# A change to a kernel

A Trainium2 kernel in Tile. Each change is traced through the code before it is run; then its result is given, and at the end why.

## The inputs

From the reference program:

~~~python
D_MODEL = 1024
BATCH = 1
SEQ = 1024
DEPTH = 2
GRID_W = 64
HEAD_DIM = 64
BLOCK = 128
A_HEADS = 8
A_KV = 2
B_HEADS = 8
B_KV = 2
WINDOW = 128
C_HEADS = 16
NA_ROWS = 8
NA_COLS = 16
MEM_LEN = 256
M_HEADS = 4
M_HEAD_DIM = 128
MEM_W = M_HEADS * M_HEAD_DIM
REL_BUCKETS = 32
REL_MAX_DIST = 128
ROPE_THETA = 10000.0
EPS = 1e-6
MIX_EVEN = A_HEADS * HEAD_DIM + B_HEADS * HEAD_DIM + MEM_W
MIX_ODD = C_HEADS * HEAD_DIM + MEM_W
SPLIT_EVEN = [A_HEADS * HEAD_DIM, A_KV * HEAD_DIM, A_KV * HEAD_DIM,
              B_HEADS * HEAD_DIM, B_KV * HEAD_DIM, B_KV * HEAD_DIM,
              MEM_W, MIX_EVEN]
SPLIT_ODD = [C_HEADS * HEAD_DIM, C_HEADS * HEAD_DIM, C_HEADS * HEAD_DIM,
             MEM_W, MIX_ODD]
IN_EVEN = sum(SPLIT_EVEN)
IN_ODD = sum(SPLIT_ODD)
N_EVEN = (DEPTH + 1) // 2
N_ODD = DEPTH // 2
kernel_name = "hybrid_grid_encoder_block"
_drawn_inputs = setup_inputs
def setup_inputs(seed: int = 0) -> dict:
    key = jax.random.key(seed)
    ks = jax.random.split(key, 16)
    f32 = jnp.float32
    nrm = lambda k, shp: jax.random.normal(k, shp, dtype=f32)
    return {
        "x": nrm(ks[0], (BATCH, SEQ, D_MODEL)),
        "mem": nrm(ks[1], (BATCH, MEM_LEN, D_MODEL)),
        "norm_gain": 1.0 + 0.05 * nrm(ks[2], (DEPTH, D_MODEL)),
        "mem_norm_gain": 1.0 + 0.05 * nrm(ks[3], (D_MODEL,)),
        "w_in_even": nrm(ks[4], (N_EVEN, D_MODEL, IN_EVEN)) * D_MODEL ** -0.5,
        "w_out_even": nrm(ks[5], (N_EVEN, MIX_EVEN, D_MODEL)) * MIX_EVEN ** -0.5,
        "q_norm_a": 1.0 + 0.05 * nrm(ks[6], (N_EVEN, HEAD_DIM)),
        "k_norm_a": 1.0 + 0.05 * nrm(ks[7], (N_EVEN, HEAD_DIM)),
        "sink_b": 0.5 * nrm(ks[8], (N_EVEN, B_HEADS)),
        "rel_bias": 0.5 * nrm(ks[9], (REL_BUCKETS, B_HEADS)),
        "w_in_odd": nrm(ks[10], (N_ODD, D_MODEL, IN_ODD)) * D_MODEL ** -0.5,
        "w_out_odd": nrm(ks[11], (N_ODD, MIX_ODD, D_MODEL)) * MIX_ODD ** -0.5,
        "rpb_c": 0.5 * nrm(ks[12], (N_ODD, C_HEADS, 2 * NA_ROWS - 1, 2 * NA_COLS - 1)),
        "w_mem_kv": nrm(ks[13], (DEPTH, D_MODEL, 2 * MEM_W)) * D_MODEL ** -0.5,
        "final_norm_gain": 1.0 + 0.05 * nrm(ks[14], (D_MODEL,)),
    }
def setup_inputs(seed=0):
    import zlib
    import numpy as np
    out = dict(_drawn_inputs(seed))
    spreads = {}
    factors = {'norm_gain': 5.645,
     'mem_norm_gain': 8.0,
     'q_norm_a': 8.0,
     'k_norm_a': 8.0,
     'sink_b': 8.0,
     'rel_bias': 3.356}
    for name, (base, spread) in spreads.items():
        noise = np.random.default_rng([zlib.crc32(name.encode()), seed]).standard_normal(out[name].shape)
        drawn = base * np.exp(spread * noise) if base else spread * noise
        out[name] = __import__('jax').numpy.asarray(drawn.astype(out[name].dtype))
    for name, factor in factors.items():
        out[name] = (out[name] * factor).astype(out[name].dtype)
    return out
~~~

## The kernel

This version passes the check below. Parts that the changes do not touch are left out, as marked.

~~~python
from collections import deque
from contextlib import ExitStack, contextmanager, nullcontext
import concourse.bass as bass
import concourse.tile as tile
import numpy as np
from concourse import mybir
F32 = mybir.dt.float32
F32R = mybir.dt.float32r
I32 = mybir.dt.int32
AF = mybir.ActivationFunctionType
OP = mybir.AluOpType
AX = mybir.AxisListType
PSUM = bass.MemoryType.PSUM
DRAM = bass.MemoryType.DRAM
T = 1024
D = 1024
KT = 8
MEM = 256
# ... lines 19 to 25 stand in the diff
    "prep": dict(w=40),
    "l0": dict(sink=300, score=20, exp=60, part=150, close=120),
    "out0": dict(w=300),
    "front": dict(w=100, norm=300, sink=20, evict=500),
    "l1": dict(first=300, sink=300, evict=300, exp=200, flip=-20, part=200, pv=-60, close=60),
    "out1": dict(sink=150),
}
ROWS = (8, 9, 10, 11, 0, 1, 2, 3, 4, 5, 6, 7)
OUT = (dict(y=(("q", "q", "k", "k", "va"), ("q", "q", "k", "k", "v"), ("H",) * 6, ("H",) * 6, ("q", "q", "k", "k", "va"),
               ("q", "q", "k", "k", "v"), ("q", "q", "k", "k", "va")),
            c=(("P", "P"), ("P", "P"), ("P", "P"), ("yb", "yb"))),
       dict(y=(("P", "P", "q", "q", "v"), ("k", "k", "k", "k", "q", "q"), ("H",) * 6, ("H",) * 6, ("P", "P", "q", "q", "v"),
               ("k", "k", "k", "k", "q", "q"), ("H",) * 6),
            c=(("H", "H"), ("H", "H"), ("mk", "sg"), ("yb", "yb"))))
# ... lines 40 to 45 left out
class Trunk:
    def __init__(self, tc, io):
        self.tc = tc
        self.nc = tc.nc
        self.io = io
# ... lines 51 to 55 left out
        self.later, self.waiting, self.copies = None, deque(), deque([], 8)
        self.pe, self.ready, self.due = self.nc.tensor, {}, 0
    def ahead(self, kind):
        n = self.offset.get(kind)
        return self.tc.high_priority(n) if n else nullcontext()
# ... lines 61 to 63 left out
    def st(self, tag, shape, dtype=F32, bufs=None, pool=None):
        tag = self.alias.get(tag, tag)
        pool = pool or self.pools.get(tag) or self.ph
        return pool.tile(list(shape), dtype, name=self.name(tag), tag=tag, bufs=bufs or self.bufs.get(tag, 1))
    def ps(self, tag, shape=(128, 512)):
        return self.pp.tile(list(shape), F32, name=self.name(tag), tag="p_" + tag, bufs=self.bufs["p_" + tag])
# ... lines 70 to 72 left out
    def phase(self, name, wsplit, side="left", **bufs):
        self.bufs = bufs
        self.wsplit = wsplit
        self.offset = AHEAD[name]
        with self.tc.tile_pool(name=name, bufs=1, reuse_waits="tile", side=side) as self.ph, \
                self.tc.tile_pool(name=name + "_ps", bufs=1, space=PSUM, reuse_waits="tile") as self.pp:
            yield
    def copy(self, out, in_, scale=1.0):
        return self.nc.scalar.activation(out, in_, AF.Copy, scale=scale)
# ... lines 82 to 84 left out
    def flip(self, outs_ins):
        for o, i in outs_ins:
            self.turned = self.fence = self.pe.transpose(o, i, self.ident)
# ... lines 88 to 108 left out
    def project(self, w, nts, moving, cols, sinks, units=tuple(range(KT // UNIT)), acc=None, now=None):
        nc = self.nc
        acc = acc or [[self.ps("pj") for _ in cols] for _ in nts]
        now = now or units
# ... lines 113 to 126 left out
    def tokens(self, w, nt, sink, natural=False):
# ... lines 128 to 133 left out
        cols = [(0, 512), (512, 512)]
        steps = self.token_steps(w, nt, moving, cols, sink)
# ... lines 136 to 140 left out
    def put_off(self):
        self.later = deque()
        yield
        self.waiting += self.later
        self.later = None
    def lazily(self, call, then=lambda r: None):
        def run():
            self.later = deque()
            r = call()
            steps, self.later = self.later, None
            for t in steps:
                yield from t
            then(r)
        self.waiting.append(run())
    def pull(self, n=None):
        while self.waiting and n != 0:
            with self.tc.issue_after(self.fence.ins) if n else nullcontext():
                if next(self.waiting[0], self) is self:
                    self.waiting.popleft()
                elif n:
                    n -= 1
    def units(self, w, nt):
        return [self.wunit(w[nt, :, u * UNIT * 128:(u + 1) * UNIT * 128]) for u in range(KT // UNIT)]
    def token_steps(self, w, nt, moving, cols, sink):
        ws = self.ready.pop(nt, None) or self.units(w, nt)
        for c, n in cols:
            a = self.ps("pj")
            for kt in range(KT):
                h, l = ws[kt // UNIT]
                mh, ml = moving(kt, c, n)
                with self.ahead("proj"):
                    for i, (s, m) in enumerate(((h, mh), (h, ml), (l, mh))):
                        self.pe.matmul(a[:, :n], s[:, kt % UNIT, :], m, start=(kt == 0 and i == 0),
                                         stop=(kt == KT - 1 and i == 2))
                if kt < KT - 1:
                    yield 3 * n
            with self.ahead("sink"):
                sink(a, c, n)
            yield 3 * n
# ... lines 180 to 186 left out
        for _ in range(3):
# ... lines 188 to 192 left out
        acc = None
# ... lines 194 to 201 left out
    def rstd_cols(self, parts, count, nb, rsqrt=None):
        nc = self.nc
        ss = self.ps("pv")
# ... lines 205 to 211 left out
    def rows_of(self, cols, nb, bank="tr"):
# ... lines 213 to 222 left out
        vt = self.st("vt", [128, 512])
# ... lines 224 to 235 left out
    def q_pair(self, w, nt, natural=False):
        nc = self.nc
        q0, q1 = (self.st("q", [128, T], F32R) for _ in range(2))
        def sink(p, c, n):
            a, b = (self.columns(t, c, n, natural) for t in (q0, q1))
            if natural:
                vt = self.st("vt", [128, 512])
                nc.vector.scalar_tensor_tensor(vt, p, 0.125, self.rows[:, c:c + n], op0=OP.mult, op1=OP.mult)
                vt = vt.rearrange("p (b r c) -> p b r c", r=16, c=8)
                self.copy(a[0:64], vt[0:64])
                self.copy(b[64:128], vt[64:128])
                nc.vector.tensor_tensor(a[64:128], vt[0:64], a[0:64], op=OP.subtract)
                nc.vector.tensor_tensor(b[0:64], vt[64:128], b[64:128], op=OP.subtract)
                return
            self.copy(a[0:64], p[0:64], 0.125)
            self.copy(b[64:128], p[64:128], 0.125)
            nc.vector.scalar_tensor_tensor(a[64:128], p[0:64], 0.125, a[0:64], op0=OP.mult, op1=OP.subtract)
            nc.vector.scalar_tensor_tensor(b[0:64], p[64:128], 0.125, b[64:128], op0=OP.mult, op1=OP.subtract)
        self.tokens(w, nt, sink)
# ... lines 255 to 262 stand in the diff
            for i in range(2):
                s = slice(64 * i, 64 * i + 64)
                h, l = (self.columns(t[i], c, n, natural) for t in (kh, kl))
                self.copy(h[s], p[s])
                nc.vector.tensor_tensor(l[s], p[s], h[s], op=OP.subtract)
            if c + n < T:
                return
            for i in range(2):
                s, o = slice(64 * i, 64 * i + 64), slice(64 - 64 * i, 128 - 64 * i)
# ... lines 272 to 278 stand in the diff
        return v
    def v_sink(self, natural):
        nc = self.nc
        v = self.st("v", [128, 8, 2, 128], F32R)
        def sink(p, c, n):
            vt = self.with_rstd(p, c, n, natural)
            if vt is p:
                vt = self.st("vt", [128, 512])
                self.copy(vt, p)
            q = self.ps("pj")
            self.flip((q[:, b * 128:(b + 1) * 128], vt[:, b * 128:(b + 1) * 128]) for b in range(4))
            o = v[:, c // 128:c // 128 + 4, :, :]
            qv = q.rearrange("p (b h d) -> p b h d", b=4, h=2)
            self.copy(o[:, :, :, 0:64], qv)
            nc.vector.tensor_tensor(o[:, :, :, 64:128], qv, o[:, :, :, 0:64], op=OP.subtract)
        return sink, v
    def values_of_two(self, w, vd, tag, bank, out, pieces=1, low=None):
# ... lines 296 to 308 left out
        for b in range(0, 8, 2):
# ... lines 310 to 327 left out
            yield 3072
    def gate(self, w, nt, tag="sg"):
        nc = self.nc
        sg = self.st(tag, [128, T])
        def sink(p, c, n):
            p = self.with_rstd(p, c, n)
            nc.scalar.activation(sg[:, c:c + n], p[:, :n], AF.Tanh, scale=0.5)
# ... lines 335 to 340 stand in the diff
        two = lambda t: t.rearrange("p (a n) -> p a n", a=2)
        with self.ahead("gate"):
            nc.vector.tensor_tensor(y, y, sg, op=OP.mult)
            if other is None:
                nc.gpsimd.tensor_tensor(sg[:, first], y[:, first], y[:, second], op=OP.subtract)
                h, l = sg.bitcast(F32R)[:, second], y.bitcast(F32R)[:, second]
                self.copy(h, y[:, second])
# ... lines 348 to 358 left out
    def gated_rows(self, sg, nt, y, yd):
        k = ROWS.index(nt)
        self.gated(sg, y, yd[k], yd[k - 6] if k >= 6 else None)
    def p_parts(self, tr, n):
        nc = self.nc
        ph = self.st("ph", [128, 512], F32R)
        pl = self.st("pl", [128, 512], F32R)
        with self.ahead("part"):
            self.copies.append(self.copy(ph[:, :n], tr[:, :n]))
            nc.vector.tensor_tensor(pl[:, :n], tr[:, :n], ph[:, :n], op=OP.subtract)
        return ph[:, :n], pl[:, :n]
# ... lines 370 to 399 left out
        ps = [self.ps("pj") for _ in range(2)]
        for kt in range(KT):
# ... lines 402 to 417 left out
    def mem_q(self, w, nt, tag="q"):
# ... lines 419 to 423 left out
        def sink(p, c, n):
            self.split(qh[:, c:c + n], ql[:, c:c + n], p[:, :n])
# ... lines 426 to 430 left out
        kh, kl = kv[:, 0, :], kv[:, 1, :]
# ... lines 432 to 454 left out
            o = self.ps("pv")
# ... lines 456 to 462 left out
    def mem_norm(self, pt, st, i=0, nb=4):
# ... lines 464 to 467 left out
    def mem_flips(self, pt, c):
        tr = self.ps("tr")
        with self.ahead("flip"):
            self.flip((tr[:, b * 128:(b + 1) * 128], pt[:, b, c * 128:(c + 1) * 128]) for b in range(4))
        return self.p_parts(tr, 512)
    def mem_pv(self, o, kv, c, parts):
        vh, vl = (kv[:, i, :].rearrange("p (c d) -> p c d", c=2)[:, c, :] for i in (2, 3))
        ph, pl = parts
# ... lines 476 to 482 stand in the diff
        nc.sync.dma_start(bias, self.io["band"][h0:h0 + 2].rearrange("h p k -> p h k"))
        for g in range(4):
            st = self.tiny(24)
            nm, sm, es, r, d = (st[:, 4 * j:4 * j + 4] for j in range(1, 6))
            pts = []
            o = self.ps("pv")
            ov = o.rearrange("p (h b q) -> p h b q", h=2, b=2)
            spans = []
            for b in range(2):
                blk = 2 * g + b
                lo, hi = max(0, blk - 1), min(8, blk + 2)
# ... lines 494 to 508 left out
            with self.ahead("exp"):
# ... lines 510 to 513 left out
                for b in range(2):
                    n = spans[b][2]
                    for i in range(2):
                        j = 2 * b + i
                        nc.scalar.activation(pts[b][:, i, :n], pts[b][:, i, :n], AF.Exp, bias=nm[:, j:j + 1],
                                             accum_out=sm[:, j:j + 1])
                nc.vector.tensor_tensor(r, sm, es, op=OP.add)
                nc.vector.reciprocal(r, r)
                for b in range(2):
# ... lines 523 to 531 stand in the diff
                tr = self.ps("tr")
                with self.ahead("flip"):
                    self.flip((tr[:, e * 256 + i * 128:e * 256 + (i + 1) * 128],
                               pts[b][:, i, (c - spans[b][0]) * 128:(c - spans[b][0] + 1) * 128])
                              for e, (b, c) in enumerate(two) for i in range(2))
                parts = self.p_parts(tr, 256 * len(two))
                self.pull(pulls)
# ... lines 539 to 554 left out
        nc, io = self.nc, self.io
# ... lines 556 to 582 left out
        part = self.st("xp", [128, 4, 2])[:, :n]
# ... lines 584 to 588 left out
        nc.vector.tensor_reduce(v, part, axis=AX.X, op=OP.add)
# ... lines 590 to 619 left out
        for kt in range(KT):
# ... lines 621 to 632 left out
        cg, sg = tables
# ... lines 634 to 659 left out
        p = self.ps("tr")[:, :n * 128]
# ... lines 661 to 698 left out
        nc, tc, io = self.nc, self.tc, self.io
        def quarter(q, parts, kps=range(4)):
# ... lines 701 to 729 left out
        units = []
# ... lines 731 to 767 left out
    def load(self, tag, src, shape=(128, T)):
        t = self.st(tag, shape, F32R)
        self.nc.sync.dma_start(t.bitcast(F32), src)
        return t
    def global_pair(self, qs, ks, v, kv, y, side):
        nc = self.nc
        kh, kl = ks
        pts = {}
        def scores(i, g, b):
            qb = qs[i][:, (2 * g + b) * 128:(2 * g + b + 1) * 128]
            s = self.ps("sa", (128, T))
            with self.ahead("score"):
                for c in range(0, T, 512):
                    nc.tensor.matmul(s[:, c:c + 512], qb, kh[:, c:c + 512], start=True, stop=False)
                    self.fence = nc.tensor.matmul(s[:, c:c + 512], qb, kl[:, c:c + 512], start=False, stop=True)
            st = self.tiny()
            pt = self.st("P", [128, T])
            with self.ahead("exp"):
                nc.vector.tensor_reduce(st[:, 0:1], s, axis=AX.X, op=OP.max, negate=True)
                nc.scalar.activation(pt, s, AF.Exp, bias=st[:, 0:1], accum_out=st[:, 1:2])
                nc.vector.reciprocal(st[:, 2:3], st[:, 1:2])
                self.normal = nc.gpsimd.tensor_scalar(pt, pt, st[:, 2:3], 0.5, op0=OP.mult, op1=OP.mult)
            pts[i, g, b] = pt
        todo = [(i, g, b) for i in range(2) for g in range(4) for b in range(2)]
        for _ in range(2):
            scores(*todo.pop(0))
            self.pull(4)
        for i in range(2):
            for g in range(4):
# ... lines 797 to 799 left out
                o = self.ps("pv")
                for c in range(0, 8, 2):
                    if c in (0, 4) and todo:
                        scores(*todo.pop(0))
                    tr = self.ps("tr")
# ... lines 805 to 809 left out
                    with self.ahead("pv"):
                        for k in range(2):
                            for part in parts:
                                nc.tensor.matmul(o[:, :256], v[:, c + k, kv, :], part[:, k * 256:(k + 1) * 256],
                                                 start=(c + k == 0 and part is parts[0]),
                                                 stop=(c + k == 7 and part is parts[1]))
                bt = self.st("bt", [64, 512])
                with self.ahead("close"):
                    self.copy(bt[:, :256], o[64:128, :256])
                    nc.vector.tensor_tensor(y[64 * i:64 * i + 64, g * 256:(g + 1) * 256], o[0:64, :256], bt[:, :256],
                                            op=OP.add)
    def near_bias(self, h):
# ... lines 822 to 892 stand in the diff
            if tag in ("v", "va"):
                t = self.st(tag, [128, 2, 2, 512], dtype)
                tiles += [t[:, 0], t[:, 1]]
            elif tag == "H":
                tiles.append(self.st(tag, [128, 2, 512], dtype, 16, self.hp))
# ... lines 898 to 900 left out
    def y_parts(self, yd, tags, kind):
        nc = self.nc
        parts = []
# ... lines 904 to 920 left out
        ready = deque()
        def load(i, u):
            t = self.st(tag, [128, 4, n])
            ts = [t[:, 0:2, :], t[:, 2:4, :]]
            for t, nt in zip(ts, (4 + i, i)):
                nc.sync.dma_start(t, w[nt].rearrange("p (j n) -> p j n", j=2)[:, :, u * n:u * n + n])
            ready.append((sd[i][:, :, u * n:u * n + n], ts))
# ... lines 928 to 951 left out
    def begin_out(self, w, first, banks, n=1):
        nc = self.nc
        for i in range(n):
            p = self.ps("pj")
            banks.append(p)
            for u in range(2):
                with self.ahead("w"):
                    raw = self.st("wraw", [128, UNIT * 128], pool=self.base, bufs=4)[:, :384]
                    nc.sync.dma_start(raw, w[i][:, u * 384:u * 384 + 384])
# ... lines 961 to 969 stand in the diff
        cut = [slice(u * 384, u * 384 + 384) for u in range(2)]
        def weights(i, kind):
            src = sd[i][:, "3124".index(kind[1]), :] if kind[0] == "s" else w[i if kind[1] == "1" else 4 + i][:, 768 * (kind[2] == "2"):]
# ... lines 973 to 977 left out
        def product(y, bank, ws, start, cols=slice(0, 512), ks=range(6)):
# ... lines 979 to 997 left out
        at = lambda c, i: c[i // 2][:, i % 2, :]
# ... lines 999 to 1035 left out
        fence = None
# ... lines 1037 to 1068 left out
        at = [xs[k // 2][:, k % 2, :] for k in range(KT)]
# ... lines 1070 to 1072 left out
        ss, rows = [self.ps("pv")[:, :2] for _ in range(2)], {}
# ... lines 1074 to 1108 left out
        cols = [slice(256 * h, 256 * h + 256) for h in range(2)]
# ... lines 1110 to 1120 left out
        first = root(0)
# ... lines 1122 to 1135 left out
    def front(self, w, pairs, order, values, plan, x1, squares, dests):
# ... lines 1137 to 1190 left out
        def end(nt, c, p, e=v):
            kind, dst = dests(nt)
            c = slice(512 * c, 512 * c + 512)
            if kind == "gate":
                t = self.st("vt", [128, 512])
                nc.scalar.activation(t, p, AF.Tanh, scale=0.5)
                e.scalar_tensor_tensor(p, t, 1.0, p, op0=OP.add, op1=OP.mult)
                nc.sync.dma_start(dst[:, c], p)
                return
            o = self.st("yb", [128, 2, 512], F32R)
            if kind == "mem":
# ... lines 1202 to 1213 stand in the diff
            with self.ahead("evict" if tag == "wq" else "sink"):
                c = self.st(tag, [128, 512])
                self.copy(c, z)
                e.tensor_tensor(c, c, x, op=OP.add)
# ... lines 1218 to 1236 left out
        first = [self.st("wq", [128, 512])] + raw(0)
        steps = operands()
        xs, parts = {}, deque()
        todo = deque((k, i) for k in "xz" for i in range(plan.count(k)))
        todo = deque((k, plan[:i].count(k)) for i, k in enumerate(plan) if k in "xz")
# ... lines 1242 to 1250 left out
        begun = 0
# ... lines 1252 to 1271 left out
                        z = self.ps(("pv", "tr")[j % 2])
# ... lines 1273 to 1322 left out
    def build(self):
        nc, tc, io = self.nc, self.tc, self.io
        with ExitStack() as ctx:
            E = ctx.enter_context
            self.dr = E(tc.tile_pool(name="dr", bufs=1, space=DRAM))
# ... lines 1328 to 1348 left out
            qd = self.dr.tile([4, 2, 128, T], F32, name="qa")
# ... lines 1350 to 1353 left out
            early = qk.enter_context(tc.tile_pool(name="qk", bufs=1, reuse_waits="tile"))
# ... lines 1355 to 1364 left out
            with self.phase("prep", ("act", "dve"), "right", p_pj=5, p_tr=3, rp=2, so=4, x=6, xt=3, rt1=2, rt2=1, rqn=1,
                            rss=3, ah=4, al=4, xv=3, xp=2, q=4, k=4):
                self.pools = {"q": early}
                with tc.tile_pool(name="start", bufs=1, reuse_waits="tile", side="right") as self.xp:
                    mq = self.project_a(qa, ka, va, qd, mem_h, kvd)
            mid = E(ExitStack())
            shared = mid.enter_context(tc.tile_pool(name="mid", bufs=1, reuse_waits="tile", side="right"))
            with self.phase("l0", ("pool", "pool"), q=4, k=4, mk=1, va=1, v=1, P=6, ph=3, pl=3, sg=2, yb=2, bt=1, vt=1, bias=1,
                            p_sa=2, p_tr=2, p_pv=1, p_pj=1):
# ... lines 1374 to 1380 stand in the diff
                def done(xs, sums, c0, n):
                    x1.extend(xs)
                    if c0 == 0:
                        new_h()
                    for kt in range(KT):
                        nc.sync.dma_start(x1d[kt][:, c0:c0 + n], xs[kt // 2][:, kt % 2, :])
# ... lines 1387 to 1398 left out
                tr = [self.ps("tr") for _ in range(2)]
                x = begun + [sa[0][:, 0, :], sa[1][:, 0, :], tr[1]]
                y = [tr[0], self.ps("pv"), sa[0][:, 1, :], sa[1][:, 1, :]]
                self.out_project(io["w_oe"], sd[0], yd[0], io["xT"], done, OUT[0], (x, y), first, 1)
            qk.close()
            gd, mqd, qd = dram(12, "g"), dram(4, "mq", (2, 128, T)), dram(8, "qc", (2, 128, T))
            with self.phase("front", ("act", "dve"), t1=8, t2=8, t3=8, t4=8, wq=8, vt=2, P=6, yb=2, p_x=5, p_y=1, p_pv=1, p_tr=1):
                self.pools = {"P": shared, "yb": shared}
                def dests(nt):
# ... lines 1408 to 1422 stand in the diff
                        x = xs[kt // 2][:, kt % 2, :]
                        nc.gpsimd.tensor_scalar(x, x, gains[kt], 1.0, op0=OP.mult, op1=OP.mult)
                    yield
                    y = self.rstd_cols(sums, len(sums), n // 128, self.inv_sqrt)
                    yield
# ... lines 1428 to 1430 left out
                    for p in (0, 1, 2, 3):
# ... lines 1432 to 1437 left out
                                nc.vector.scalar_tensor_tensor(o, o, gains[2 * p + i], rows, op0=OP.mult, op1=OP.mult)
                        nc.sync.dma_start(io["out"][2 * p:2 * p + 2, :, c0:c0 + n].rearrange("k p t -> p k t"), x)
                self.offset = AHEAD["out1"]
# ... lines 1441 to 1452 stand in the diff
            if j:
                qa = [self.load("q", qd[j][i]) for i in range(2)]
            with self.put_off():
                sg = [self.gate(w, E_G + k) for k in (j, 8 + j)]
                if j < 3:
                    next_mq = self.mem_q(w, E_QM + j + 1, tag=("v", "q")[j % 2])
                else:
                    qb = self.q_pair(w, E_QB, True)
            self.global_pair(qa, ka[kv], va, kv, y, side)
            self.gated_rows(sg[0], j, y, yd)
            if j == 3:
                kb = self.k_pair(w, E_KB, True)
# ... lines 1465 to 1471 left out
        for j in range(4):
            y = self.st("yb", [128, T])
            with self.put_off():
                if j < 3:
                    next_qb = self.q_pair(w, E_QB + j + 1, True)
                if j < 2:
                    sg = self.gate(w, E_G + 4 + j)
            if j == 3:
                first = self.y_parts(yd, OUT[0]["y"][0], "y11")
                begun = []
                self.lazily(lambda: self.gate(w, E_G + 6), lambda sg: self.gated_rows(sg, 6, y6, yd))
# ... lines 1483 to 1489 stand in the diff
            elif j == 2:
                y6, sgs = y, []
# ... lines 1492 to 1531 stand in the diff
            while self.due > 0:
                n = next(todo, None)
                if n is None:
                    return
                self.due -= n
        fill(16 * 1536)
        def scores(n):
            kh, kl = (kvm[n // 2][:, e, :] for e in range(2))
            q = qs.popleft()
            pt, st = self.st("P", [128, 4, MEM]), self.tiny()
            for i in range(0, 4, 2):
# ... lines 1543 to 1549 left out
                with self.ahead("exp"):
                    nc.vector.tensor_reduce(st[:, i:i + 2], s.rearrange("p (b k) -> p b k", b=2), axis=AX.X, op=OP.max,
                                            negate=True)
                    for b in range(2):
                        nc.scalar.activation(pt[:, i + b, :], s[:, b * MEM:(b + 1) * MEM], AF.Exp,
                                             bias=st[:, i + b:i + b + 1], accum_out=st[:, 8 + i + b:9 + i + b])
                    self.mem_norm(pt, st, i, 2)
                fill(SLOT)
# ... lines 1558 to 1563 stand in the diff
            h, g = divmod(n, 2)
            if g == 0:
                y = self.st("yb", [128, T])
                if h < 3:
                    with self.ahead("first"):
                        kvm[h + 1] = self.load("k", kvd[h + 1], (128, 4, MEM))
            now, pt = pt, scores(n + 1) if n < 7 else None
            o = self.ps("pv")
            for c in range(2):
                parts = self.mem_flips(now, c)
                fill(SLOT)
                self.mem_pv(o, kvm[h], c, parts)
            with self.ahead("close"):
# ... lines 1577 to 1623 stand in the diff
    t = np.arange(T).reshape(16, 8, 8)
    return t.transpose(1, 0, 2).reshape(-1)
def _constants():
# ... lines 1627 to 1659 left out
    d["w_oo"] = _tiles(rows(a["w_out_odd"][0]))
# ... lines 1661 to 1676 left out
    at = np.zeros((128, 5, 128), np.int64)
# ... lines 1678 to 1684 left out
    we = a["w_in_even"][0]
# ... lines 1686 to 1695 left out
    io = {k: nc.dram_tensor(k, v.shape, mybir.dt.from_np(v.dtype), kind="ExternalInput").ap() for k, v in arrays.items()}
# ... lines 1697 to 1704 left out
~~~

## The check

Each version is built for the chip and then run in the instruction-level simulator with its race detector on. The run must end, and the outputs must be finite and agree with the reference within bounds. A version can fail by a data race, a semaphore race, a deadlock, NaN or inf, wrong values, a read of memory that it has not written, or a refusal by the build. The simulator fills memory that was never written with NaN and refuses most reads of bytes that still belong to an earlier tile. Tile gives a tile its slot at its first write; tiles of one tag take their slots in the order in which the code first writes them, while other ready work may be reordered; a deadlock over slots is found when the kernel is built. The race detector takes semaphore waits and drains, with what follows from them, as order. Queue order serves between TensorE's matmuls and transposes, except in the row-tile case below; on another engine it does not order a compute instruction's write after an earlier compute instruction's read, whatever the distance. It also counts as data races, when nothing orders them, two engines on one PSUM bank and 32-partition quadrant, reads included; two matmuls from different row tiles of one tiling mode into one bank and quadrant; and two Pool instructions in which different Q7 cores both read or both write the same 16 partitions, the cores being counted from each operand's start partition. A wait on an engine's compute instruction covers its earlier compute instructions. Most reads of SBUF or PSUM bytes last written under another tensor's name are refused, padding included.

## Change 1, to the kernel above

~~~diff
--- before.py
+++ after.py
@@ -19,7 +19,9 @@
 EPS = 1e-6
 NEG = -1e30
 UNIT = 4
-SLOT = 5800
+SLOT = 5500
+STEP = 2020
+SIDE = (2, 2, 2, 2)
 E_QA, E_KA, E_VA, E_QB, E_KB, E_VB, E_QM, E_G = 0, 4, 5, 6, 10, 11, 12, 16
 O_Q, O_K, O_V, O_QM, O_G = 0, 8, 16, 24, 28
 AHEAD = {
@@ -255,8 +257,11 @@
         return q0, q1
     def k_pair(self, w, nt, natural=False):
         nc = self.nc
-        kh, kl = zip(*[[self.st("k", [128, T], F32R) for _ in range(2)] for _ in range(2)])
+        ks = []
         def sink(p, c, n):
+            if not ks:
+                ks.extend([self.st("k", [128, T], F32R) for _ in range(2)] for _ in range(2))
+            kh, kl = zip(*ks)
             p = self.with_rstd(p, c, n)[:, :n]
             if natural:
                 p = p.rearrange("p (b r c) -> p b r c", r=16, c=8)
@@ -272,7 +277,7 @@
                 nc.sync.dma_start(kh[i][o, :].bitcast(F32), kh[i][s, :].bitcast(F32))
                 nc.sync.dma_start(kl[i][o, :].bitcast(F32), kl[i][s, :].bitcast(F32))
         self.tokens(w, nt, sink)
-        return [(kh[i], kl[i]) for i in range(2)]
+        return ks
     def v_pair(self, w, nt, natural=False):
         sink, v = self.v_sink(natural)
         self.tokens(w, nt, sink, natural)
@@ -335,6 +340,14 @@
             nc.vector.scalar_tensor_tensor(sg[:, c:c + n], sg[:, c:c + n], 1.0, p[:, :n], op0=OP.add, op1=OP.mult)
         self.tokens(w, nt, sink)
         return sg
+    def gate_out(self, w, nt, dst, cols=((0, 512), (512, 512))):
+        nc = self.nc
+        def sink(p, c, n):
+            t = self.st("vt", [128, 512])
+            nc.scalar.activation(t, p, AF.Tanh, scale=0.5)
+            nc.vector.scalar_tensor_tensor(t, t, 1.0, p, op0=OP.add, op1=OP.mult)
+            nc.sync.dma_start(dst[:, c:c + n], t)
+        return self.token_steps(w, nt, lambda kt, c, n: tuple(t[kt][:, c:c + n] for t in self.h), list(cols), sink)
     def gated(self, sg, y, dst, other=None):
         nc = self.nc
         first, second = slice(0, 512), slice(512, T)
@@ -476,7 +489,7 @@
         with self.ahead("pv"):
             for e, (a, b) in enumerate(((vh, ph), (vl, ph), (vh, pl))):
                 self.pe.matmul(o, a, b, start=c + e == 0, stop=c * e == 2)
-    def window_pair(self, qs, ks, v, kv, h0, sink, y, pulls):
+    def window_pair(self, qs, ks, v, kv, h0, sink, y, pulls, side):
         nc = self.nc
         kh, kl = ks
         bias = self.st("bias", [128, 2, 384])
@@ -523,9 +536,12 @@
                     n = spans[b][2]
                     for i in range(2):
                         j = 2 * b + i
-                        nc.gpsimd.tensor_scalar(pts[b][:, i, :n], pts[b][:, i, :n], r[:, j:j + 1], 0.5,
-                                                op0=OP.mult, op1=OP.mult)
+                        normal = nc.gpsimd.tensor_scalar(pts[b][:, i, :n], pts[b][:, i, :n], r[:, j:j + 1], 0.5,
+                                                         op0=OP.mult, op1=OP.mult)
             todo = [(b, c) for b in range(2) for c in range(spans[b][0], spans[b][1])]
+            with self.tc.issue_after(normal.ins):
+                for _ in range(SIDE[g % 4]):
+                    next(side, None)
             self.pull(pulls)
             for t in range(0, len(todo), 2):
                 two = todo[t:t + 2]
@@ -822,71 +838,97 @@
         bm = self.st("bm", [128, 5, 128])
         self.nc.sync.dma_start(bm, self.io["offsets"][h])
         return bm
-    def near_head(self, q, ks, v, i, bm, y, side, pulls):
-        nc = self.nc
-        kh, kl = ks
-        p0 = 64 * i
-        pts = {}
-        acc = [self.ps("pv") for _ in range(2)]
-        def flips(j):
-            b0, b1 = max(0, j - 1), min(8, j + 2)
-            tr = self.ps("tr")
-            with self.ahead("flip"):
-                self.flip((tr[:, (b - b0) * 128:(b - b0 + 1) * 128], pts[b][:, (j - b + 1) * 128:(j - b + 2) * 128])
-                          for b in range(b0, b1))
-            return self.p_parts(tr, (b1 - b0) * 128)
-        def values(j, parts):
-            b0, b1 = max(0, j - 1), min(8, j + 2)
-            with self.ahead("pv"):
-                for part in parts:
-                    for a in range(2):
-                        lo, hi = max(b0, 4 * a), min(b1, 4 * a + 4)
-                        if lo < hi:
-                            nc.tensor.matmul(acc[a][:, (lo - 4 * a) * 128:(hi - 4 * a) * 128], v[:, j, i, :],
-                                             part[:, (lo - b0) * 128:(hi - b0) * 128],
-                                             start=(part is parts[0] and j == (0, 3)[a]),
-                                             stop=(part is parts[1] and j == (4, 7)[a]), skip_group_check=True)
-        def close(a):
-            bt = self.st("bt", [64, 512])
-            with self.ahead("close"):
-                self.copy(bt, acc[a][64:128, :])
-                nc.vector.tensor_tensor(y[p0:p0 + 64, a * 512:(a + 1) * 512], acc[a][0:64, :], bt, op=OP.add)
-        def scores(b):
-            lo, hi = max(0, b - 1), min(8, b + 2)
-            n = (hi - lo) * 128
+    def near(self, made, load_q, load_v, gate, yd, fill):
+        nc = self.nc
+        pts, parts, acc, pair = {}, {}, {}, {}
+        first = (made["q0"], made["k0"], made["v0"])
+        bms = deque(made["bm"])
+        def span(b):
+            return max(0, b - 1), min(8, b + 2)
+        def scores(n):
+            h, b = divmod(n, 8)
+            q, ks = pair[h // 2]["q"][h % 2], pair[h // 2]["k"][h % 2]
+            kh, kl = ks
+            lo, hi = span(b)
+            w = (hi - lo) * 128
             s = self.ps("s")
             qb = q[:, b * 128:(b + 1) * 128]
-            with self.ahead("score"):
-                nc.tensor.matmul(s[:, :n], qb, kh[:, lo * 128:hi * 128], start=True, stop=False)
-                self.fence = nc.tensor.matmul(s[:, :n], qb, kl[:, lo * 128:hi * 128], start=False, stop=True)
+            self.pe.matmul(s[:, :w], qb, kh[:, lo * 128:hi * 128], start=True, stop=False)
+            self.pe.matmul(s[:, :w], qb, kl[:, lo * 128:hi * 128], start=False, stop=True)
             pt = self.st("pn", [128, 384])
             st = self.tiny()
             k0 = (lo - b + 1) * 128
-            o = pt[:, k0:k0 + n]
+            o = pt[:, k0:k0 + w]
+            bm = bms[0]
             bias = bm[:, 2:5:2, :] if b == 0 else bm[:, 0:3:2, :] if b == 7 else bm[:, 1:4, :]
             with self.ahead("exp"):
                 nc.vector.tensor_tensor_reduce(o.rearrange("p (k e) -> p k e", e=128),
-                                               s[:, :n].rearrange("p (k e) -> p k e", e=128), bias,
-                                               op0=OP.add, op1=OP.max, scale=1.0, scalar=NEG, accum_out=st[:, 0:1])
-                nc.vector.tensor_scalar(st[:, 1:2], st[:, 0:1], -1.0, None, op0=OP.mult)
-                nc.scalar.activation(o, o, AF.Exp, bias=st[:, 1:2], accum_out=st[:, 2:3])
+                                               s[:, :w].rearrange("p (k e) -> p k e", e=128), bias,
+                                               op0=OP.add, op1=OP.min, scale=-1.0, scalar=-NEG, accum_out=st[:, 0:1])
+                nc.scalar.activation(o, o, AF.Exp, bias=st[:, 0:1], scale=-1.0, accum_out=st[:, 2:3])
                 nc.vector.reciprocal(st[:, 3:4], st[:, 2:3])
-                normal = nc.gpsimd.tensor_scalar(o, o, st[:, 3:4], 0.5, op0=OP.mult, op1=OP.mult)
-            pts[b] = pt
-            if b in (3, 7):
-                with self.tc.issue_after(normal.ins):
-                    next(side, None)
-        for b in range(10):
-            if b < 8:
-                scores(b)
-            if b > 1:
-                parts = flips(b - 2)
-            self.pull(pulls)
-            if b > 1:
-                values(b - 2, parts)
-            if b == 6:
-                close(0)
-        close(1)
+                nc.gpsimd.tensor_scalar(o, o, st[:, 3:4], 0.5, op0=OP.mult, op1=OP.mult)
+            pts[n] = pt
+        def flips(n):
+            h, j = divmod(n, 8)
+            b0, b1 = span(j)
+            tr = self.ps("tr")
+            self.flip((tr[:, (b - b0) * 128:(b - b0 + 1) * 128], pts[8 * h + b][:, (j - b + 1) * 128:(j - b + 2) * 128])
+                      for b in range(b0, b1))
+            return self.p_parts(tr, (b1 - b0) * 128)
+        def values(n):
+            h, j = divmod(n, 8)
+            b0, b1 = span(j)
+            if j == 0:
+                acc[h] = [self.ps("pv") for _ in range(2)]
+            v = pair[h // 2]["v"]
+            for part in parts[n]:
+                for a in range(2):
+                    lo, hi = max(b0, 4 * a), min(b1, 4 * a + 4)
+                    if lo < hi:
+                        self.pe.matmul(acc[h][a][:, (lo - 4 * a) * 128:(hi - 4 * a) * 128], v[:, j, h % 2, :],
+                                       part[:, (lo - b0) * 128:(hi - b0) * 128],
+                                       start=(part is parts[n][0] and j == (0, 3)[a]),
+                                       stop=(part is parts[n][1] and j == (4, 7)[a]), skip_group_check=True)
+            if j in (4, 7):
+                close(h, j // 5)
+        def close(h, a):
+            bt = self.st("bt", [64, 512])
+            p0, o, y = 64 * (h % 2), acc[h][a], pair[h // 2]["y"]
+            with self.ahead("close"):
+                self.copy(bt, o[64:128, :])
+                nc.vector.tensor_tensor(y[p0:p0 + 64, a * 512:(a + 1) * 512], o[0:64, :], bt, op=OP.add)
+        for n in range(128 + 4):
+            if 3 <= n < 131:
+                parts[n - 3] = flips(n - 3)
+            if n < 128:
+                j, at = divmod(n, 16)
+                if at == 0:
+                    if j == 0:
+                        q, k, v = first
+                    else:
+                        q, k, v = pair.pop("q"), made[f"k{j}"], None
+                    pair[j] = dict(q=q, k=k, v=v or pair.pop("v"))
+                scores(n)
+                if n % 8 == 7:
+                    bms.popleft()
+                    if n < 8 * 14:
+                        bms.append(self.near_bias(n // 8 + 2))
+                if j < 7 and at == 2:
+                    pair["q"] = load_q(j + 1)
+                if j < 7 and at == 5:
+                    pair["v"] = load_v(j + 1)
+                if at == 4:
+                    pair[j]["y"] = self.st("yb", [128, T])
+                if at == 0 and j or n == 124:
+                    k = j - (at == 0)
+                    pair[k]["g"] = gate(k)
+            if n >= 4:
+                values(n - 4)
+                if (n - 4) % 16 == 15:
+                    j = (n - 4) // 16
+                    self.gated_rows(pair[j]["g"], j, pair[j]["y"], yd)
+            fill(n)
     def halves(self, tags, dtype=F32):
         tiles = []
         for tag in tags:
@@ -961,9 +1003,9 @@
                     h, l = self.w_parts(raw, self.either())
                 for k in range(3):
                     for e, (s, m) in enumerate(((h, 0), (h, 1), (l, 0))):
-                        nc.tensor.matmul(p, s[:, k, :], first[3 * u + k][m], start=u + k + e == 0,
-                                         stop=u == 1 and k + e == 4, skip_group_check=True)
-                    yield
+                        self.pe.matmul(p, s[:, k, :], first[3 * u + k][m], start=u + k + e == 0,
+                                       stop=u == 1 and k + e == 4, skip_group_check=True)
+                    yield 1536
     def out_project(self, w, sd, yd, res, done, tags, banks, first, begun, last=False):
         nc = self.nc
         xb, yb = banks
@@ -1202,12 +1244,12 @@
                 h, l = (o[:, i, :] for i in range(2))
                 self.copy(h, p, 128.0 ** -0.5)
                 nc.vector.scalar_tensor_tensor(l, p, 128.0 ** -0.5, h, op0=OP.mult, op1=OP.subtract)
-            else:
-                for i in range(2):
-                    s, r = slice(64 * i, 64 * i + 64), slice(64 - 64 * i, 128 - 64 * i)
-                    self.copy(o[s, i, :], p[s], 0.125)
-                    nc.vector.scalar_tensor_tensor(o[r, i, :], p[s], 0.125, o[s, i, :], op0=OP.mult, op1=OP.subtract)
-            nc.sync.dma_start(dst[:, :, c].rearrange("i p n -> p i n"), o.bitcast(F32))
+                nc.sync.dma_start(dst[:, :, c].rearrange("i p n -> p i n"), o.bitcast(F32))
+                return
+            self.copy(o[:, 0, :], p, 0.125)
+            nc.vector.scalar_tensor_tensor(o[:, 1, :], p, 0.125, o[:, 0, :], op0=OP.mult, op1=OP.subtract)
+            for i in range(2):
+                nc.sync.dma_start(dst[i].rearrange("(e p) n -> p e n", e=2)[:, :, c], o[64 * i:64 * i + 64].bitcast(F32))
         def plus(a, b, op=OP.add):
             nc.vector.tensor_tensor(a, a, b, op=op)
         def finish(x, z, n1, tag, e=v):
@@ -1374,7 +1416,7 @@
                 self.pools = {"q": early, "k": early, "va": early, "P": shared, "yb": shared}
                 self.raw = True
                 self.pulls = 0, 2
-                first, begun = self.even(we, ka, qa, va, mq, qd, kvd[0], yd[0], sd[0])
+                first, begun = self.even(we, ka, qa, va, mq, qd, kvd[0], yd[0], sd[0], sd[1])
                 self.raw = False
                 rows1 = self.st("rows1", [128, 512], pool=self.base)
                 x1 = []
@@ -1408,15 +1450,15 @@
                     if nt >= O_G:
                         return "gate", gd[nt - O_G]
                     return ("mem", mqd[nt - O_QM]) if nt >= O_QM else ("q", qd[nt])
-                pairs = [(O_G + g, O_G + g + 1) for g in (8, 10, 0, 2, 4)] + [(O_QM, O_QM + 1), (O_QM + 2, O_QM + 3)]
+                pairs = [(O_G + g, O_G + g + 1) for g in (8, 10, 0, 2)] + [(n, n + 1) for n in (O_Q, O_QM, O_QM + 2, O_Q + 2, O_Q + 4, O_Q + 6)]
                 v2 = self.values_of_two(wo[O_V:O_V + 2], vd[0], "t4", ("y", "pv"), "vt", 4, nc.vector)
-                self.front(wo, pairs, (0, 1, 2, 5, 6, 3, 4), v2, "x.x.V2V2V2V1V2V2V2V1x2z2V2V2V2V1V2V2V2V1x2z2x2z2z2z2", x1, rows1, dests)
+                self.front(wo, pairs, (0, 1, 2, 5, 6, 3, 4, 7, 8, 9), v2, "x.x.V2V2V2V1V2V2V2V1x2z2V2V2V2V1V2V2V2V1x2z2x2z2z2z2", x1, rows1, dests)
             self.pools = {}
             mid.close()
             self.alias = {"P": "k"}
-            with self.phase("l1", ("pool", "pool"), q=4, k=8, mk=1, v=2, pn=6, ph=4, pl=4, sg=1, yb=2, bt=1, vt=2, bm=2,
+            with self.phase("l1", ("pool", "pool"), q=4, k=8, v=2, pn=6, ph=4, pl=4, sg=1, yb=2, bt=1, vt=2, bm=2,
                             p_s=2, p_tr=2, p_pv=2, p_pj=2):
-                first, begun = self.odd(wo, kvd[1], yd[1], vd, sd[1], mqd, qd, gd)
+                first, begun = self.odd(wo, kvd[1], yd[1], vd, mqd, qd, gd)
                 def done(xs, sums, c0, n):
                     gains = [self.gain[:, 24 + kt:25 + kt] for kt in range(KT)]
                     for kt in range(2):
@@ -1441,12 +1483,13 @@
                 x = begun + [self.ps("s") for _ in range(2)]
                 y = [self.ps(t) for t in ("tr", "tr", "pv", "pv")]
                 self.out_project(io["w_oo"], sd[1], yd[1], x1d, done, OUT[1], (x, y), first, 2, last=True)
-    def even(self, w, ka, qa, va, mq, qd, kvd, yd, sd):
+    def even(self, w, ka, qa, va, mq, qd, kvd, yd, sd, sd2):
         nc = self.nc
         kvm = self.load("mk", kvd[0], (128, 4, MEM))
         sink = self.st("sink", [128, 8])
         nc.scalar.dma_start(sink, self.io["sink_b"].to_broadcast([128, 8]))
         side = self.weight_sums(self.io["w_oe"], sd, "bias", nc.gpsimd)
+        side2 = self.weight_sums(self.io["w_oo"], sd2, "mk", nc.gpsimd)
         for j in range(4):
             kv = j // 2
             y = self.st("yb", [128, T])
@@ -1483,7 +1526,7 @@
                 self.lazily(lambda: self.gate(w, E_G + 7), sgs.append)
                 self.waiting.append(self.begin_out(self.io["w_oe"], first, begun))
                 self.pull(10)
-            self.window_pair(qb, kb[j // 2], vb, j // 2, 2 * j, sink, y, 1 if j == 2 else 2)
+            self.window_pair(qb, kb[j // 2], vb, j // 2, 2 * j, sink, y, 1 if j == 2 else 2, side2)
             self.pull()
             if j < 2:
                 self.gated_rows(sg, 4 + j, y, yd)
@@ -1492,40 +1535,66 @@
             qb = next_qb
         self.gated_rows(sgs[0], 7, y, yd)
         return first, begun
-    def opening(self, w, kvd, vd, mqd, gate, yd):
+    def odd(self, w, kvd, yd, vd, mqd, qd, gd):
         nc, tc = self.nc, self.tc
         self.pe = Pinned(tc, nc.tensor)
+        def gate(k):
+            sg = self.st("sg", [128, T])
+            nc.sync.dma_start(sg, gd[k])
+            return sg
+        def load_q(j):
+            return [self.load("q", qd[O_Q + j][i]) for i in range(2)]
+        def load_v(j):
+            return self.load("v", vd[j // 2][j % 2], (128, 8, 256)).rearrange("p b (h d) -> p b h d", h=2)
         with self.ahead("first"):
             kvm = {0: self.load("k", kvd[0], (128, 4, MEM))}
             load = lambda n: self.load("q", mqd[n // 2][:, :, n % 2 * 512:n % 2 * 512 + 512].rearrange("i p n -> p i n"), (128, 2, 512))
             qs = deque(load(n) for n in range(2))
-        made = {}
-        def lazily(name, call):
+        made, first, begun = {}, [], []
+        def keys(j):
             self.later = deque()
-            made[name] = call()
+            made[f"k{j}"] = self.k_pair(w, O_K + j)
             steps, self.later = self.later, None
-            for t in steps:
-                yield from t
+            return steps[0]
         of_two = lambda k, tag, pieces: self.values_of_two(w[O_V + k:O_V + k + 2], vd[k // 2], tag, ("pj",), "ph", pieces, nc.vector)
+        half = lambda k, c: (O_G + k, self.gate_out(w, O_G + k, gd[k], [(c, 512)]))
         def work():
             a, b, c = of_two(2, "v", 1), of_two(4, "k", 2), of_two(6, "v", 1)
-            q0 = lazily("q0", lambda: self.q_pair(w, O_Q))
-            first = next(q0)
+            g = self.gate_out(w, O_G + 6, gd[6])
+            now = next(g)
             next(a)
-            yield first
-            yield from q0
+            yield now
+            yield from g
             next(b)
             yield from a
             next(c)
             yield from b
+            self.ready[O_K] = self.units(w, O_K)
+            for _ in range(12):
+                yield next(c)
+            k = keys(0)
+            now = next(k)
+            self.ready[O_K + 1] = self.units(w, O_K + 1)
+            yield now
+            yield from k
             made["bm"] = [self.near_bias(i) for i in range(2)]
-            k0 = lazily("k0", lambda: self.k_pair(w, O_K))
-            self.ready[O_K] = self.units(w, O_K)
             yield from c
-            made["v"] = self.load("v", vd[0][0], (128, 8, 256)).rearrange("p b (h d) -> p b h d", h=2)
-            self.ready[O_Q + 1] = self.units(w, O_Q + 1)
-            yield from k0
-            yield from lazily("q1", lambda: self.q_pair(w, O_Q + 1))
+            made["v0"] = load_v(0)
+            todo = [(O_K + 1, keys(1)), (O_K + 2, keys(2)), half(4, 0), (O_K + 3, keys(3)), half(4, 512), (O_K + 4, keys(4)),
+                    (O_K + 5, keys(5)), half(5, 0), (O_K + 6, keys(6)), half(5, 512), (O_K + 7, keys(7)),
+                    (O_G + 7, self.gate_out(w, O_G + 7, gd[7]))]
+            for i, (_, steps) in enumerate(todo):
+                now = next(steps)
+                if i + 1 < len(todo):
+                    nt = todo[i + 1][0]
+                    self.ready[nt] = self.units(w, nt)
+                yield now
+                for k, now in enumerate(steps):
+                    if i == 0 and k == 3:
+                        made["open"] = True
+                    yield now
+            first.extend(self.y_parts(yd, OUT[1]["y"][0], "y11"))
+            yield from self.begin_out(self.io["w_oo"], first, begun, 2)
         todo = work()
         def fill(cols):
             self.due += cols
@@ -1558,6 +1627,8 @@
             if n + 2 < 8:
                 with self.ahead("first"):
                     qs.append(load(n + 2))
+            elif n == 7:
+                made["q0"] = load_q(0)
             return pt
         pt = scores(0)
         for n in range(8):
@@ -1577,47 +1648,12 @@
                 self.copy(y[:, g * 512:(g + 1) * 512], o)
             if g:
                 self.gated_rows(gate(8 + h), 8 + h, y, yd)
-        while not ("q1" in made):
+        while "open" not in made:
             fill(1)
         self.due = 0
-        self.waiting.append(todo)
+        self.near(made, load_q, load_v, gate, yd, lambda n: fill(STEP))
+        deque(todo, 0)
         self.pe = nc.tensor
-        return made
-    def odd(self, w, kvd, yd, vd, sd, mqd, qd, gd):
-        nc = self.nc
-        def qkv(j, q=None):
-            v = self.load("v", vd[j // 2][j % 2], (128, 8, 256)).rearrange("p b (h d) -> p b h d", h=2)
-            bm = [self.near_bias(2 * j + i) for i in range(2)]
-            return bm, self.k_pair(w, O_K + j), v, q or self.q_pair(w, O_Q + j)
-        def gate(k):
-            sg = self.st("sg", [128, T])
-            nc.sync.dma_start(sg, gd[k])
-            return sg
-        made = self.opening(w, kvd, vd, mqd, gate, yd)
-        now = [made[k] for k in ("bm", "k0", "v", "q0")]
-        side = self.weight_sums(self.io["w_oo"], sd, "mk", nc.gpsimd)
-        for j in range(8):
-            bm, ks, v, q = now
-            y = self.st("yb", [128, T])
-            if j < 7:
-                with self.put_off():
-                    now = qkv(j + 1, None if j else made["q1"])
-            else:
-                first = self.y_parts(yd, OUT[1]["y"][0], "y11")
-                begun, sgs = [], []
-                self.lazily(lambda: self.gate(w, O_G + 6), lambda sg: self.gated_rows(sg, 6, y6, yd))
-                self.lazily(lambda: self.gate(w, O_G + 7, "k"), sgs.append)
-                self.waiting.append(self.begin_out(self.io["w_oo"], first, begun, 2))
-            for i in range(2):
-                self.near_head(q[i], ks[i], v, i, bm[i], y, side, 2)
-            if j < 7:
-                self.pull()
-            if j < 6:
-                self.gated_rows(gate(j), j, y, yd)
-            if j == 6:
-                y6 = y
-        self.pull()
-        self.gated_rows(sgs[0], 7, y, yd)
         return first, begun
 _HALVES = np.arange(64).reshape(2, 2, 16).transpose(1, 0, 2).reshape(-1)
 def _perm():
~~~

### Trace

1. Hunks in order.
- Constants: `SLOT` 5800 to 5500, new `STEP`, `SIDE`.
- `k_pair`: the four tag "k" tiles are made in the first sink; `ks` is returned, filled later.
- `gate_out`: new, tag "vt", writes `gd`.
- `window_pair`: Pool side steps behind `normal`.
- `near` replaces `near_head`: tags pn, ph, pl, bt, yb, sg, bm, q, k, v; banks s, tr, pv.
- `begin_out`: `self.pe`, yields 1536.
- `front`: new layout of `qd`.
- l0: `sd[1]` sums through tag "mk". Front: ten pairs instead of seven. l1: `mk=1` dropped.
- `odd` and `opening` merged; K, gate halves and `begin_out` come from `work()`.

2. Layout of q. Now `o[:,0,:]` is the high part and `o[:,1,:]` the low. `dst[i].rearrange("(e p) n -> p e n", e=2)[:, :, c]` is [64,2,512], as is `o[64*i:64*i+64]`. Rows 0-63 of `qd[nt][i]` get the high part, rows 64-127 the low. Head 1 formerly had them swapped. Does that matter? `k_pair` DMAs `kh[i][s]` into `kh[i][o]`, and `kl` likewise, so both halves of K are equal. The sum over 128 rows is the same. Every byte of rows 0-127 is written over both `c`.

3. Coverage. Front makes gates 8-11 and 0-3, all eight q and four mem q. `work()` makes gate 6, halves of 4 and 5, and gate 7. `near` needs gates 0-7 and q 0-7. `order` names 0..9 once each. The plan string has five x and five z; it was already so with seven pairs, so it need not name each pair. The loop that uses it is left out.

4. Softmax sign. The output is -(s+bias), the accumulator is its min from 1e30, so minus the max. `Exp` with `scale=-1.0, bias=st[:, 0:1]` gives exp(s+bias-max). This holds if `scale` multiplies the sum; the builder's definition is not printed and the Trainium skill does not say. Masked entries become 1e30, and exp of their negative is 0. `st[:, 0:1]`, 2:3 and 3:4 are each written before use.

5. Is K ready in time? Each token tile yields 16 x 1536 = 24576 columns, a half 12288. `open` is set at the fifth step of K1, so about 16896 remain, and each trip takes 2020.
- K1's last sink runs past 15360: n=7, needed at 16.
- K2 ends at 41472, about n=20, needed at 32.
- K3 ends at 78336, n=38, needed at 48.
- K4: last sink past 113664, n=56, needed at 64.
- K5 ends at 139776, n=68, needed at 80.
- K6: n=86, needed at 96. K7: n=104, needed at 112.
- Gate 4's second half ends at 90624, n=44, read at 80. Gate 5's last sink passes 187392, n=92, read at 96. Gate 7's passes 236544, n=117, read at 124.
No list `ks` is empty at its read.

6. Is K too early, with 8 slots? K2's first sink comes past 16896+10752=27648, at fill(13). K0 head 0 was last read at scores(7), but head 1 is read until scores(15). The copy into K2's third tile therefore waits for scores(15), later in code. Does the pinned PE order close a cycle? K2's second column uses the other `pj` bank. The bank held by the waiting sink is next wanted by half(4,0), which begins past 41472, about n=20, after scores(15). Scores 14 and 15 need `s` banks, freed by DVE work that may go ahead of the waiting copy. No cycle.

7. The same for later pairs. K3's first sink is past 64512, n=31, after scores(31). K4: 101376, n=50, after 47. K5: 125952, n=62, one trip before scores(63), while the next bank user starts at 139776, n=69. K6: n=80 after 79. K7: n=98 after 95. If the opening runs a few steps further ahead, the sinks move one to three trips earlier and the bank users move with them; K2 would be at n=11 against 18, still past 15.

8. Opening slots of "k". K0's first sink follows a, b, twelve steps of c and eight of K0, near the 27th of 32 fills, at about n=6. Live are kvm[3], two P and four K0: 7 of 8. `next(c)` twelve times needs at least twelve yields left: 49152/3072 is about 16. The generator's inner lines are left out.

9. Other tags. pn: before scores(n), flips(n-3) has read up to n-2, so n-3, n-2, n-1 and n are live, 4 of 6. ph and pl: two live of 4. pv: `values` takes two banks at j=0, after `close(h,1)` at the preceding j=7. `j // 5` gives 0 for 4 and 1 for 7, and the start flags are those of the earlier routine: the first matmul clears the bank's bits and later ones overwrite where the bit is clear, as the Trainium skill's PSUM page states. bm: head n//8+2 is loaded after the last read of head n//8; the last is 15.

10. q: `load_q(j+1)` at 16j+2 takes slots last read at 16j-1. v: `load_v(j+1)` at 16j+5, with values(16j-1) at 16j+3. sg: `gate(k)` at 16(k+1), used at 16(k+1)+3; the last at 124, used at 131. yb: y(j) is first written in `close` at 16j+8, after y(j-1) was gated at 16j+3. `q0` is loaded when n==7 and `v0` before `open`.

11. `y_parts` for y11 runs once demand passes 238080: n=117. It takes two k and two q slots of pair 6 (last read at 111) and one v slot (values(111), at n=115). It needs no rows of nt 6 or 7, as the old call came before those. `begin_out` then holds both `pj` banks, when nothing else wants one. `deque(todo, 0)` drains the rest; 132 x 2020 = 266640 exceeds 256512 anyway.

12. Weights. `self.ready[nt]` holds one next set while one is in use, and both halves of a gate have their own set. The pop happens at `next(steps)`, after the assignment. `keys` returns `steps[0]`; the deferred branch of `tokens` is left out, but one `tokens` call makes one `steps`.

13. "mk". In l1 the tag remains for `OUT[1]`, and `self.bufs.get(tag, 1)` gives it one slot. In l0 the one slot holds the even `kvm`, which the memory heads read; the side steps start in `window_pair`. The mem calls are left out, but `mem_q` is made for j<3 in the first loop, so the four heads fit there. Steps: SIDE 2 x 4 g x 4 j = 32, against 16 heads x 2 before. All sums for `sd[1]` are therefore still made. The [128,4,n] tile was a "mk" tile before.

14. `gate_out`: ScalarE and VectorE read PSUM and write SBUF, each with one PSUM input, which the Trainium skill's PSUM page allows. Raw mode is off, so no rstd factor is missing. New Pool operands span 128 partitions from 0, in step with their neighbours.

15. Weighing. The riskiest access is K2's first write at fill(13), two scores before its slots are free; it closes because the next user of that `pj` bank comes about n=20. What remains open is unseen: the front's plan loop, `scale`, and the mem calls of l0. The forecast is that it passes.

Verdict before the run: it passes the check (chance of passing: 77 in 100).

### Result

The version passed the check.

## Why change 1 passed

A near version produced NaN or inf:

~~~text
NonfiniteError: g5_9308 has 65536 nan elements, 50%
~~~

From that version to this one:

~~~diff
--- before.py
+++ after.py
@@ -921,6 +921,7 @@
                 if at == 4:
                     pair[j]["y"] = self.st("yb", [128, T])
-                if at == 12:
-                    pair[j]["g"] = gate(j)
+                if at == 0 and j or n == 124:
+                    k = j - (at == 0)
+                    pair[k]["g"] = gate(k)
             if n >= 4:
                 values(n - 4)
~~~

The tightest place is the DRAM round trip of gate 5. `work()` writes `gd[5]` in two halves, and `gate(5)` loads it inside `near`. From `open`, the last step of `half(5, 512)`, which holds its sink and store, starts at column 187392. Since 2020 x 92 = 185840 and 2020 x 93 = 187860, it runs in `fill(92)`. `fill(n)` is the last call of a trip.

The near version had `if at == 12: pair[j]["g"] = gate(j)`. That loads gate 5 at n = 92, before `fill(92)` had traced the store. Columns 512 to 1023 were unwritten: 128 x 512 = 65536 elements, 50% of [128, 1024], as the message counts. `g5_9308` is likely `gd[5]`.

Dependencies follow the order in which the code writes instructions, so a load written before its store does not wait for that store.

Now `if at == 0 and j or n == 124` loads gate 5 at n = 96, four trips after the store. The other gates had room even before: gate 4's last sink comes at n = 44, against a near-version load at 76. Gate 7's comes at n = 117, against 124 in both versions. Gate 6 is done in the opening and gates 0 to 3 in the front. The rule comes from the code's trace order and the checker's NaN fill.

On a chip. No chip run of this version is shown, and a pass in the simulator leaves that open.

The trace in hindsight. The forecast was right. Step 5 decided it: "Gate 5's last sink passes 187392, n=92, read at 96" is the margin that the near run shows to be needed. Step 15 nevertheless named K2's tiles as the riskiest access, and no run shows trouble there. 

The pass settles the doubts over `scale`, the front's plan and the memory heads of l0, for the simulator only. The NaN also bounds step 7's doubt: had the opening run two steps (3072 columns) further, the store would have started at 184320, inside `fill(91)`, before the load at n = 92. Steps 3, 8, 12 and 13 rested partly on left-out lines.

To carry over. When a DRAM tile is produced by a column-budgeted generator and loaded at a fixed loop trip, compute the trip in which its last store is written, and check that the load comes in a later trip or after that trip's `fill`.
